# A change to a kernel

A Trainium2 kernel in raw Bass. Each change is traced through the code before it is run; then its result is given, and at the end why.

## The inputs

From the reference program:

~~~python
D_MODEL = 1024
BATCH = 1
SEQ = 256
DEPTH = 2
DEC_BATCH = 8
DEC_SEQ = 1
PAST_LEN = 1024
PAGE_SIZE = 128
N_EVEN = (DEPTH + 1) // 2
N_ODD = DEPTH // 2
MIX_WIDTH = D_MODEL
CONV_CH = MIX_WIDTH // 2
CONV_GROUPS = 8
CONV_W = 3
SGU_CH = MIX_WIDTH // 2
SGU_GROUPS = 4
SGU_GROUP_CH = SGU_CH // SGU_GROUPS
CHUNK = 128
N_HEADS = 16
HEAD_DIM = MIX_WIDTH // N_HEADS
N_KV_HEADS = 4
GROUP = N_HEADS // N_KV_HEADS
ROPE_DIM = HEAD_DIM // 4
ROPE_THETA = 500000.0
IDX_HEADS = 8
IDX_DIM = 64
IDX_ROPE_DIM = IDX_DIM // 4
TOPK_MAX = 256
Q_BLOCK = 64
D_FF = 256 * ((8 * D_MODEL // 3 + 255) // 256)
N_EXPERTS = 8
TOP_K = 2
D_EXPERT = D_MODEL
ALPHA = (2 * DEPTH) ** 0.25
BETA = (8 * DEPTH) ** -0.25
LN_EPS = 1e-5
EVEN_IN = 3 * CONV_CH + 2 * SGU_CH
EVEN_SPLITS = [CONV_CH, 2 * CONV_CH, 3 * CONV_CH, 3 * CONV_CH + SGU_CH]
Q_END = N_HEADS * HEAD_DIM
K_END = Q_END + N_KV_HEADS * HEAD_DIM
V_END = K_END + N_KV_HEADS * HEAD_DIM
QI_END = V_END + IDX_HEADS * IDX_DIM
~~~

The reference program's inputs, by name, type and shape:

~~~text
x_prompt: float32 [1, 256, 1024]
x_sample: float32 [8, 1, 1024]
cache_k: float32 [1, 80, 128, 4, 64]
cache_v: float32 [1, 80, 128, 4, 64]
cache_kidx: float32 [1, 80, 128, 64]
state_conv: float32 [1, 8, 2, 512]
page_table: int32 [8, 8]
ln1_g: float32 [2, 1024]
ln1_b: float32 [2, 1024]
ln2_g: float32 [2, 1024]
ln2_b: float32 [2, 1024]
w_in_even: float32 [1, 1024, 2560]
conv_w: float32 [1, 3, 512]
sgu_ln_g: float32 [1, 512]
sgu_ln_b: float32 [1, 512]
sgu_w: float32 [1, 4, 128, 128]
sgu_b: float32 [1, 4, 128]
w_out_even: float32 [1, 1024, 1024]
ffn_w1: float32 [1, 1024, 2816]
ffn_w3: float32 [1, 1024, 2816]
ffn_w2: float32 [1, 2816, 1024]
w_in_odd: float32 [1, 1024, 2120]
w_out_odd: float32 [1, 1024, 1024]
router_w: float32 [1, 1024, 8]
router_b: float32 [1, 8]
moe_w1: float32 [1, 8, 1024, 1024]
moe_w3: float32 [1, 8, 1024, 1024]
moe_w2: float32 [1, 8, 1024, 1024]
~~~

## The kernel

This version passes the check below. Parts that the changes do not touch are left out, as marked.

~~~python
from contextlib import ExitStack
import numpy as np
import concourse.bass as bass
from concourse import mybir
F32 = mybir.dt.float32
I32 = mybir.dt.int32
U32 = mybir.dt.uint32
ALU = mybir.AluOpType
ACT = mybir.ActivationFunctionType
AX = mybir.AxisListType.X
P = 128
D = 1024
KD = D // P
TP, TS = 256, 8
T = TP + TS
# ... lines 16 to 19 left out
CAP = 96
WIDE = 128
ROUNDS = -(-(TP + TS) // CAP)
MAXP = NE + 2 * (TP + TS) // CAP
# ... lines 24 to 34 left out
V_LN1G, V_LN1B, V_LN2G, V_LN2B, V_SG, V_SB, V_CW, NVEC = 0, 16, 32, 48, 64, 68, 72, 84
QI, KI, KK, VV, QQ = 0, 4, 5, 7, 9
ROPED = [QI, QI + 1, QI + 2, QI + 3, KI, KK, KK + 1] + [QQ + c for c in range(KD)]
class Count:
    def __init__(self, sem):
        self.sem, self.base, self.k, self.phase = sem, 0, 0, 0
    def inc(self, ins, by=1):
        ins.then_inc(self.sem, by)
        self.k += by
        return self.base + self.k
    def enter(self, i, per):
        self.start, self.per = self.base + self.k, per
        self.base, self.k, self.phase = self.start + i * per, 0, self.start
    def leave(self, n):
        assert self.k == self.per, (self.k, self.per)
        self.base, self.k = 0, self.start + n * self.per
        self.phase = 0
def build(nc, x_prompt, x_sample, cache_k, cache_v, cache_kidx, state_conv, page_table,
# ... lines 53 to 57 left out
    with ctx:
# ... lines 59 to 61 left out
        def sem(name):
            return ctx.enter_context(nc.semaphore(name))
# ... lines 64 to 78 left out
        vec = sb("vec", [P, NVEC])
# ... lines 80 to 119 left out
        iotac = sb("iotac", [P, CAP])
# ... lines 121 to 124 left out
        ident = square[:, 0, :]
        rot = square[:, 1, :]
        swap = square[:, 2, :]
        before = square[:, 3, :]
        all1 = square[:, 4, :]
        ps = [ctx.enter_context(nc.psum_tensor(f"ps{i}", [P, 512], F32)) for i in range(8)]
# ... lines 131 to 146 left out
        S = [scr[:, 2048 + 1024 * i:3072 + 1024 * i].rearrange("p (u h s) -> p u h s", u=2, h=2) for i in range(2)]
# ... lines 148 to 175 left out
        xrow = flat(hT)[:, 0:3072].rearrange("p (t d) -> p t d", t=3)
        xgT = flat(hT)[:, 3072:4096]
        hTs = flat(hT)[:, 4096:5120].rearrange("p (t h q) -> p t h q", t=4, h=2)
        hmid = flat(yT)[:, 1024:2048].rearrange("p (t n) -> p t n", t=4)
        xg = flat(rw)[:, 0:D]
        orow = flat(yT)[:, 0:1024].rearrange("p (t n) -> p t n", t=4)
        sel = scr[:, 0:3 * CAP].rearrange("p (t s) -> p t s", t=3)
# ... lines 183 to 198 left out
        silug = silu[:].rearrange("p a t -> p (a t)")[:, 0:512].rearrange("p (a n) -> p a n", a=2)
        sgb = flat(hT)[:, 0:512].rearrange("p (g i) -> p g i", g=4)
        def slab(s, k, n):
            return slot[s][:, 0:k * n].rearrange("p (k n) -> p k n", k=k)
        consts_in, even_in, idx_in = sem("consts_in"), sem("even_in"), sem("idx_in")
        ident_in, xs_in, x_in = sem("ident_in"), sem("xs_in"), [sem(f"x_in{t}") for t in range(2)]
        first_in = sem("first_in")
        xs_t, xs_copied = sem("xs_t"), sem("xs_copied")
        slab_in = [sem(f"slab_in{s}") for s in range(NSLOT)]
        pool_consts, causal_w = sem("pool_consts"), sem("causal_w")
        group_done = sem("group_done")
        group_free = sem("group_free")
        silu_done = sem("silu_done")
        even_t, even_tc = sem("even_t"), sem("even_tc")
        sq_done = sem("sq_done")
        strips_done, part_done, rg_done = sem("strips_done"), sem("part_done"), sem("rg_done")
        fold_done, hid_done, biased = sem("fold_done"), sem("hid_done"), sem("biased")
        strip_ready = sem("strip_ready")
        stats_done, var_done, std_done = sem("stats_done"), sem("var_done"), sem("std_done")
        centred, x_ready = sem("centred"), sem("x_ready")
        vt_done, vt_copied = sem("vt_done"), sem("vt_copied")
        z_done, z_t, z_copied = sem("z_done"), sem("z_t"), sem("z_copied")
        rot_done, roped, cosd = sem("rot_done"), sem("roped"), sem("cosd")
        tok_t, tok_copied = sem("tok_t"), sem("tok_copied")
        dots_done, rel_done, rel_used = sem("dots_done"), sem("rel_done"), sem("rel_used")
        sc_clear = sem("sc_clear")
        lg_done, lg_read, exp_done = sem("lg_done"), sem("lg_read"), sem("exp_done")
        on_done, ot_done, own_done, own_read = sem("on_done"), sem("ot_done"), sem("own_done"), sem("own_read")
        pt_done, pt_copied, o_done, o_copied = sem("pt_done"), sem("pt_copied"), sem("o_done"), sem("o_copied")
        idx_done, mask_in, kiw_in = sem("idx_done"), sem("mask_in"), sem("kiw_in")
        ki_in, ki_t, ki_copied = sem("ki_in"), sem("ki_t"), sem("ki_copied")
        wrow_done, prep_done, qi_ready, wm_done = sem("wrow_done"), sem("prep_done"), sem("qi_ready"), sem("wm_done")
        sdots_done, srel_done, sscore_done, x_copied = sem("sdots_done"), sem("srel_done"), sem("sscore_done"), sem("x_copied")
        ge_done, tally_done, key_read = sem("ge_done"), sem("tally_done"), sem("key_read")
        qw_done = sem("qw_done")
        k_in = [[sem(f"k_in{i}{j}") for j in range(4)] for i in range(2)]
        v_in = [sem(f"v_in{i}") for i in range(2)]
        k_t, k_copied, k_mm = sem("k_t"), sem("k_copied"), sem("k_mm")
        smax_done, sexp_done = sem("smax_done"), sem("sexp_done")
        spt_done, spt_copied, sv_done, om_done = sem("spt_done"), sem("spt_copied"), sem("sv_done"), sem("om_done")
        so_t, so_done = sem("so_t"), sem("so_done")
        route_in, route_done, gate_e = sem("route_in"), sem("route_done"), sem("gate_e")
        xt_t, xt_copied, rows_stored = sem("xt_t"), sem("xt_copied"), sem("rows_stored")
        passes_stored = sem("passes_stored")
        wr_ready, wr_t, wr_copied = sem("wr_ready"), sem("wr_t"), sem("wr_copied")
# ... lines 244 to 250 stand in the diff
        gated, h_done, h_t, h_copied, o_free = sem("gated"), sem("h_done"), sem("h_t"), sem("h_copied"), sem("o_free")
        res_in = [sem(f"res_in{t}") for t in range(3)]
        zeros_ready, rows_cleared = sem("zeros_ready"), sem("rows_cleared")
        fvar, fstd, final_ready = sem("fvar"), sem("fstd"), sem("final_ready")
        even_stored, state_stored, kv_stored, y_stored = (
            sem("even_stored"), sem("state_stored"), sem("kv_stored"), sem("y_stored"))
        dchain, tchain = sem("dchain"), sem("tchain")
        block = ctx.enter_context(nc.Block())
        S_EIN, S_EOUT, S_UP, S_UPLAST = (0, 1, 2, 3, 4), (5, 0), (1, 2, 3, 4, 5), 0
        S_DOWN, S_OIN, S_OOUT = (1, 2, 3, 4), (5, None, 1, 2, 3), (4, 5)
        EIN_ORDER = (4, 1, 2, 3, 0)
        TURN = (4, 5, 7)
        G_EIN = KD // 2
        MIX_ORDER = ((0, 0), (1, 0), (0, 1), (1, 1), (1, 2), (0, 2), (1, 3), (0, 3))
        G_MIX = G_EIN + 16
        G_EOUT = G_MIX + 8
        G_UP = G_EOUT + KD
        G_DOWN = G_UP + 2 * KF
        G_OIN = G_DOWN + KD
        G_OOUT = G_OIN + 18
        kdim = "(k p) n -> p k n"
        THIN = 64
        def tiles_at(i):
            return (0, 3, 5, 7, 11, 13)[i] if isinstance(i, int) else 3 * i - 2
        def rows_at(i):
            return CAP * i if isinstance(i, int) and i < 4 else CAP * i + WIDE - CAP
        def moe_slab(s):
            if s < 4:
                return slot[s][:, :].rearrange("p (k w n) -> p k w n", k=2, w=2)
            return slab(s, 4, D)
        def up_views(s):
            v = slot[s][:, :].rearrange("p (w k n) -> p w k n", w=2, k=KD)
            return v[:, 0], v[:, 1]
        @block.sync
        def _(sp):
            last = [None] * NSLOT
            def slot_free(s, value):
                if last[s] is not None:
                    sp.wait_ge(group_done, last[s])
                last[s] = value
            def load(s, dst, src):
                sp.dma_start(dst, src).then_inc(slab_in[s], 16)
            sp.dma_start(ident, c_square[0]).then_inc(ident_in, 16)
            for t in range(2):
                sp.dma_start(xtok[:, t, :], x_prompt[0, P * t:P * t + P, :]).then_inc(x_in[t], 16)
# ... lines 296 to 388 left out
            def next_expert(i):
                e = sp.value_load(qlist[0:1, i:i + 1] if isinstance(i, int) else qlist[0:1, bass.ds(i, 1)],
# ... lines 391 to 414 left out
        def _(pool):
            pool.memset(ones[:], 1.0 / D).then_inc(pool_consts, 1)
            pool.memset(one8[:], 1.0).then_inc(pool_consts, 1)
            pool.iota(iota24[:], pattern=[[0, 3], [1, 8]], base=0, channel_multiplier=0,
                      allow_small_or_imprecise_dtypes=True).then_inc(pool_consts, 1)
            pool.iota(iotac[:], pattern=[[1, CAP]], base=1, channel_multiplier=0,
# ... lines 421 to 439 left out
            pool.affine_select(out=wsr, in_=wsr, pattern=[[0, 4], [-1, P]], compare_op=ALU.is_ge, fill=0.0,
                               base=0, channel_multiplier=1).then_inc(causal_w, 1)
# ... lines 442 to 512 left out
            for t in range(3):
                m = P if t < 2 else 8
                pool.wait_ge(xhat_done, t + 1)
                for k in range(2):
                    pool.indirect_dma_start(out=r_rows, out_offset=bass.IndirectOffsetOnAxis(
                                                ap=rowk[0:m, t, k:k + 1].bitcast(U32), axis=0),
                                            in_=xrow[0:m, t, :], in_offset=None).then_inc(rows_stored, 16)
            pool.wait_ge(rows_stored, 96)
            pool.dma_start(xg[0:CAP], r_rows[CAP:2 * CAP, :]).then_inc(xg_in, 16)
            def rows_of(i, n):
                return r_rows[rows_at(i):rows_at(i) + n, :] if isinstance(i, int) else r_rows[bass.ds(rows_at(i), n), :]
            def one_pass(i, nt, fetch=CAP):
                pool.wait_ge(xq_t, 2 * i + 4)
# ... lines 526 to 549 left out
        def _(pe):
# ... lines 551 to 553 left out
            def arrived(s, by=16):
                loads[s].k += by
                pe.wait_ge(slab_in[s], loads[s].base + loads[s].k)
            def bank():
                g = done.base + done.k
# ... lines 559 to 612 left out
            def turn_rows(c):
# ... lines 614 to 616 left out
                for t in range(3):
                    m = P if t < 2 else 8
                    mm = pe.transpose(ps[TURN[c % 3]][0:m, P * t:P * t + P], rT[:, c, P * t:P * t + m], ident)
# ... lines 620 to 628 left out
            for q in range(4):
                b = bank()
                for t in range(2):
                    if q == 0:
                        pe.wait_ge(x_in[t], 16)
                    for c in range(2):
                        mm = pe.transpose(b[:, 256 * c + P * t:256 * c + P * t + P],
                                          xtok[:, t, 256 * q + P * c:256 * q + P * c + P], ident)
# ... lines 637 to 644 left out
            for n, s in enumerate(S_EIN[0:4]):
# ... lines 646 to 651 left out
                if n == 1:
# ... lines 653 to 660 left out
                    for g in range(4):
                        mm = pe.transpose(ps[7][:, P * g:P * g + P], wsr[:, g, :], ident)
# ... lines 663 to 665 left out
                if n == 3:
                    pe.wait_ge(x_ready, 4)
                    pe.wait_ge(even_tc, 2)
                    for t in range(2):
                        for c in range(4):
                            mm = pe.transpose(ps[6 + t][:, P * c:P * c + P], hT[:, 16 + c, P * t:P * t + P], ident)
# ... lines 672 to 684 left out
            def tails():
                pe.wait_ge(z_done, 1)
                for c in range(4):
                    mm = pe.transpose(ps[6][0:10, P * c:P * c + P], zlast[:, c, :], ident)
                mm.then_inc(z_t, 1)
                for c in range(4):
                    mm = pe.transpose(ps[7][0:8, P * c:P * c + P], hT[:, 16 + c, TP:T], ident)
# ... lines 692 to 704 left out
            def up(s, by=32, first=False):
                arrived(s, by)
                for j in range(2):
                    for a, v in enumerate(up_views(s)):
                        ready = (lambda k: (x_ready, 4 + k + 1)) if first and j == 0 and a == 0 else None
# ... lines 710 to 714 left out
            for n, sl in enumerate(S_UP[1:] + S_UP + (S_UPLAST,)):
                up(sl, first=(n == 0))
# ... lines 717 to 720 left out
            for i in range(2):
                for pair in range(2):
# ... lines 723 to 725 left out
                    for j in range(2):
                        c = 4 * i + 2 * pair + j
                        first = (lambda k: (group_free, G_UP + 2 * k + 2)) if c == 0 else None
                        group(lambda k: slab(pr[k // 11], 11, 256)[:, k % 11, P * j:P * j + P],
                              lambda k: hT[:, k, :], KF, ready=first)
# ... lines 731 to 738 left out
                        for a in range(4):
                            mm = pe.transpose(ps[6 + c % 2][:, P * a:P * a + P], kiraw[:, c, P * a:P * a + P], ident)
# ... lines 741 to 760 left out
            def dots(u):
                t, c0 = u // 2, 2 * (u % 2)
                L = P * (t + 1)
# ... lines 764 to 820 left out
            for i in range(KD):
# ... lines 822 to 834 left out
                if i == 6:
# ... lines 836 to 838 left out
                    for t in range(2):
                        for c in range(4):
                            mm = pe.transpose(ps[5 + t][:, P * c:P * c + P], hT[:, KK + c, P * t:P * t + P], ident)
                    mm.then_inc(tok_t, 1)
                if i == 7:
                    pe.wait_ge(tok_copied, 2)
                    for c in range(4):
                        pe.transpose(ps[5][0:8, P * c:P * c + P], hT[:, KK + c, TP:T], ident)
# ... lines 847 to 852 left out
            def k_unit(n, jj, j):
# ... lines 854 to 858 left out
                for r in range(4):
                    mm = pe.transpose(ps[i % 2][:, P * r:P * r + P],
                                      kraw[n % 2][j][:, 256 * r + P * jj:256 * r + P * jj + P], ident)
# ... lines 862 to 870 left out
            def logits(u):
                t, c0 = u // 4, 2 * (u % 4)
                L = P * (t + 1)
# ... lines 874 to 887 left out
            def probs_t(u, half):
# ... lines 889 to 894 left out
                for c in range(2):
                    for k in range(nb):
                        mm = pe.transpose(ps[6][:, P * (c * nb + k):P * (c * nb + k) + P],
                                          S[u % 2][:, half, c, P * k:P * k + P], ident)
# ... lines 899 to 917 left out
            def heads_t(u):
                pe.wait_ge(on_done, u + 1)
                for c in range(2):
                    mm = pe.transpose(ps[7][:, 256 + P * c:256 + P * c + P], on[u % 2][:, P * c:P * c + P], ident)
# ... lines 922 to 977 left out
            for u in range(4, 8):
# ... lines 979 to 983 left out
                if u == 5:
                    pe.wait_ge(sexp_done, 1)
                    for a in range(2):
                        for r in range(4):
                            mm = pe.transpose(ps[2 + a][:, P * r:P * r + P],
                                              SS[:, 512 * a + P * r:512 * a + P * r + P], ident)
                    mm.then_inc(spt_done, 1)
                if u == 6:
                    pe.wait_ge(spt_copied, 2)
                    pe.transpose(ps[2][0:8, 0:P], SS[:, 1024:1032], ident).then_inc(spt_done, 1)
                if u == 7:
                    sample_values(1)
                values(u, 0)
                values(u, 1)
                if u == 6:
                    pe.wait_ge(spt_copied, 3)
                    sample_values(0)
            for par in range(2):
                pe.wait_ge(om_done, par + 1)
            for j in range(2):
                for par in range(2):
                    mm = pe.matmul(ps[0][:, 32 * j:32 * j + 32], om[par][:, P * j:P * j + P], pickq,
                                   start=(par == 0), stop=(par == 1))
            mm.then_inc(so_t, 1)
            heads_t(7)
            pe.wait_ge(so_done, 1)
            pe.wait_ge(o_copied, 8)
            for n, sl in enumerate(S_OOUT):
                arrived(sl, 64)
                for j in range(4):
                    c = 4 * n + j
                    group(lambda k: slab(sl, KD, 512)[:, k, P * j:P * j + P], y, KD)
                    if c:
                        turn_rows(c - 1)
                    if c == 5:
                        router(0)
            turn_rows(KD - 1)
            router(1).then_inc(l_done, 1)
            pe.wait_ge(l_copied, 1)
            for t in range(3):
                m = P if t < 2 else 8
                mm = pe.matmul(ps[6][0:m, 288 + 8 * t:296 + 8 * t], lsb[:, P * t:P * t + m], comb[:], start=True, stop=True)
            mm.then_inc(route_done, 1)
            def keep_busy(n):
                for _ in range(n):
                    pe.matmul(ps[2][:, 0:2 * P], ident, square[:, 1:3, :].rearrange("p a q -> p (a q)"), start=True, stop=True)
            keep_busy(9)
            pe.wait_ge(chosen, 1)
            for t in range(4):
                m = 8 if t == 2 else P
                out = ps[6][0:m, 320 + 8 * t:328 + 8 * t]
                last = min(t, 2)
                for k in range(last + 1):
                    mk = P if k < 2 else 8
                    w = before if k == t else all1
                    mm = pe.matmul(out, w[0:mk, 0:m], choice[0:mk, 2, k, :], start=(k == 0), stop=(k == last))
            mm.then_inc(counted, 1)
# ... lines 1041 to 1054 stand in the diff
                for a in range(2):
                    for c in range(4):
                        mm = pe.transpose(ps[a][:, cap * c:cap * c + cap], xg[0:cap, P * (4 * a + c):P * (4 * a + c) + P],
                                          square[0:cap, 0, 0:cap])
                    mm.then_inc(xq_t, 1)
            def one_pass(i, nt, after):
                base, cap = tiles_at(i), max(32 * nt, CAP)
                turned = (3, 7, 3) if nt < 4 else (2, 3, 2, 3)
                def hidden_t(t):
                    pe.wait_ge(h_done, base + (t + 1 if nt < 4 else max(t + 1, 3 + t % 2)))
                    if t >= 2:
                        pe.wait_ge(h_copied, base + t - 1)
                    for half in range(2):
                        mm = pe.transpose(ps[turned[t]][:, P * half:P * half + P], hmid[:, t, P * half:P * half + P], ident)
                    mm.then_inc(h_t, 1)
                def down(t, m):
                    if m % 4 == 0:
                        pe.wait_ge(h_copied, base + t + 1)
                    for j in range(4):
                        mm = pe.matmul(ps[4 + t][32 * j:32 * j + 32, 0:256],
# ... lines 1075 to 1082 stand in the diff
                        for j in range(4):
                            mm = pe.matmul(ps[t][32 * j:32 * j + 32, :].rearrange("p (w n) -> p w n", w=2),
                                           xgT[:, cap * k + 32 * t:cap * k + 32 * t + 32],
                                           moe_slab(k // 2)[:, k % 2, :, 256 * j:256 * j + 256],
                                           start=(k == 0), stop=(k == KD - 1))
                        if k == KD - 1:
                            mm.then_inc(w13_done, 1)
                    if k in (1, 3, 5):
                        mm.then_inc(k_used, 1)
                if not isinstance(i, int) or i:
                    pe.wait_ge(o_free, tiles_at(i))
                hidden_t(0)
                hidden_t(1)
                pe.wait_ge(xg_in, 16 * (i + 1))
                rows_t(after)
                arrived(4)
                for t in range(nt):
                    for m in range(4):
                        mm = down(t, m)
                    if t + 2 < nt:
                        hidden_t(t + 2)
                mm.then_inc(m_used, 1)
                arrived(5)
                for t in range(nt):
                    for m in range(4, KD):
                        mm = down(t, m)
                    mm.then_inc(w2_done, 1)
            one_pass(0, 3, CAP)
            one_pass(1, 2, CAP)
            one_pass(2, 2, WIDE)
            one_pass(3, 4, CAP)
            one_pass(4, 2, CAP)
            with pe.Fori(5, n) as i:
                for s in range(NSLOT):
                    loads[s].enter(i - 5, 32 if s < 4 else 16)
                one_pass(i, 3, CAP)
                for s in range(NSLOT):
                    loads[s].leave(n - 5)
        @block.scalar
        def _(act):
            act.dma_start(xstok, x_sample[:, 0, :]).then_inc(xs_in, 16)
            act.wait_ge(first_in, 16)
            act.dma_start(square[:, 1:5, :], c_square[1:5].rearrange("a p q -> p a q")).then_inc(consts_in, 16)
            norms, cen = [0], [0]
            def squares(n, src, ready):
                for c in range(n):
                    act.wait_ge(ready[0], ready[1] + c + 1)
                    act.activation(sqT[:, c, :], src[:, c, :], ACT.Square).then_inc(sq_done, 1)
            def ki_copy(b):
                act.wait_ge(ki_t, b + 1)
                act.copy(kiT[:, b], ps[6 + b % 2][:, :]).then_inc(ki_copied, 1)
            def open_norm(raw, scaled, g0, g, b, beside=None):
                act.mul(scaled[:, :, T], vec[:, g:g + KD], -1.0)
                act.copy(scaled[:, :, T + 1], vec[:, b:b + KD])
                for c in range(KD):
                    act.wait_ge(group_free, g0 + c + 1)
                    act.activation(sqT[:, c, :], raw[:, c, :], ACT.Square).then_inc(sq_done, 1)
                    act.activation(scaled[:, c, 0:T], raw[:, c, :], ACT.Identity,
                                   scale=vec[:, g + c:g + c + 1]).then_inc(rg_done, 1)
                    if beside:
                        beside(c)
            def norm(n, dst, src, g, b, between=None):
# ... lines 1145 to 1147 left out
                for c in range(n):
                    cen[0] += 1
                    act.wait_ge(centred, cen[0])
                    act.activation(dst[:, c, :], src[:, c, :], ACT.Identity, scale=vec[:, g + c:g + c + 1],
                                   bias=vec[:, b + c:b + c + 1]).then_inc(x_ready, 1)
# ... lines 1153 to 1176 left out
            open_norm(rT, xw, G_EOUT, V_LN1G, V_LN1B)
            norm(KD, rT, rT, V_LN1G, V_LN1B, between=lambda c: silus(c // 4) if c in (3, 7) else None)
# ... lines 1179 to 1188 left out
            def evac(i, dst):
                act.wait_ge(group_done, G_OIN + i + 1)
                act.copy(dst, ps[(G_OIN + i) % NB][:, 0:T]).then_inc(group_free, 1)
            def relus(u):
                L = P * (u // 2 + 1)
# ... lines 1194 to 1213 left out
            for i in range(KD):
# ... lines 1215 to 1224 left out
                if i == 3:
                    act.wait_ge(sscore_done, 1)
                    for e in range(2):
                        act.copy(X[:, 0:1024].rearrange("q (c e p) -> q e c p", c=4, e=2)[:, e],
                                 ps[5 + e][:, :].rearrange("q (c p) -> q c p", c=4)).then_inc(x_copied, 1)
                    act.copy(X[:, 1024:1032], ps[7][:, 272:280]).then_inc(x_copied, 1)
                if i == 6:
                    act.wait_ge(tok_t, 1)
                    for t in range(2):
                        act.copy(ktv[:, t, :], ps[5 + t][:, :]).then_inc(tok_copied, 1)
                if i == 7:
                    act.wait_ge(tok_t, 2)
                    act.copy(kvs[:], ps[5][0:8, :]).then_inc(tok_copied, 1)
                    act.copy(kit[:, 0:2, :], ps[6][:, 0:128].rearrange("p (t d) -> p t d", t=2)).then_inc(tok_copied, 1)
                    act.copy(kit[0:8, 2, :], ps[6][0:8, 128:192]).then_inc(tok_copied, 1)
            def k_copy(n, jj, j):
# ... lines 1241 to 1244 left out
                act.copy(KT[n % 2][:, j, jj, :], ps[i % 2][:, :]).then_inc(k_copied, 1)
            def exps(u, half):
                L = P * (u // 4 + 1)
                act.wait_ge(lg_read, 2 * u + half + 1)
                for c in range(2):
                    col = 4 * (u % 4) + 2 * c + half
                    row_ = S[u % 2][:, half, c, 0:L]
                    ins = act.activation(row_, row_, ACT.Exp, bias=stat[:, col:col + 1],
                                         accum_out=stat[:, 16 + col:17 + col])
                ins.then_inc(exp_done, 1)
            def probs_by_key(u, half):
# ... lines 1256 to 1260 left out
                act.copy(PT[v % 2][:, 0:n], ps[6][:, 0:n]).then_inc(pt_copied, 1)
            def heads_out(u):
                t, c0 = u // 4, 2 * (u % 4)
                act.wait_ge(ot_done, u + 1)
                act.copy(yT[:, c0:c0 + 2, P * t:P * t + P],
# ... lines 1266 to 1276 left out
                    heads_out(u - 1)
                k_copy(u, 0, 2)
                k_copy(u, 0, 3)
                probs_by_key(u, 0)
                k_copy(u, 1, 0)
                exps(u + 1, 0)
                probs_by_key(u, 1)
                k_copy(u, 1, 1)
                exps(u + 1, 1)
                k_copy(u, 1, 2)
                k_copy(u, 1, 3)
            exps(5, 0)
            exps(5, 1)
            for u in range(4, 8):
                probs_by_key(u, 0)
                heads_out(u - 1)
                probs_by_key(u, 1)
                if u < 6:
                    exps(u + 2, 0)
                    exps(u + 2, 1)
                if u == 4:
                    act.wait_ge(smax_done, 1)
                    act.activation(SS, SS, ACT.Exp, bias=sst[:, 2:3], accum_out=sst[:, 3:4]).then_inc(sexp_done, 1)
                if u == 5:
                    act.wait_ge(spt_done, 1)
                    for a in range(2):
                        act.copy(PTs[:, 4 * a:4 * a + 4, :].rearrange("p r q -> p (r q)"),
                                 ps[2 + a][:, :]).then_inc(spt_copied, 1)
                if u == 6:
                    act.wait_ge(spt_done, 2)
                    act.copy(PTs[0:8, 8, :], ps[2][0:8, 0:P]).then_inc(spt_copied, 1)
            heads_out(7)
            act.activation(tstd, eps[:, 0:1].to_broadcast([P, 3]), ACT.Sqrt)
            for c in range(KD):
                if c == KD - 1:
                    act.wait_ge(l_done, 1)
                    act.copy(lsb, ps[6][:, 0:T]).then_inc(l_copied, 1)
                act.wait_ge(xt_t, c + 1)
                act.copy(xrow[:, 0:2, P * c:P * c + P],
                         ps[TURN[c % 3]][:, 0:2 * P].rearrange("p (t d) -> p t d", t=2))
                act.copy(xrow[0:8, 2, P * c:P * c + P], ps[TURN[c % 3]][0:8, 2 * P:3 * P]).then_inc(xt_copied, 1)
            act.wait_ge(tvar_done, 3)
            act.activation(tstd, mv[:, :, 1], ACT.Sqrt, bias=eps[:, 0:1]).then_inc(tstd_done, 1)
            act.wait_ge(tscale_done, 1)
            act.wait_ge(xt_copied, KD)
            for t in range(3):
# ... lines 1323 to 1328 stand in the diff
            act.wait_ge(rows_cleared, 16)
            n = act.value_load(npass[0:1, 0:1], min_val=NE, max_val=MAXP)
            def one_pass(i, nt):
                base = tiles_at(i)
                turned = (3, 7, 3) if nt < 4 else (2, 3, 2, 3)
                for t in range(nt):
                    act.wait_ge(w13_done, base + t + 1)
                    if t >= 2:
                        act.wait_ge(h_done, base + t - 1)
                    act.activation(silug[:, t % 2, :], ps[t][:, 0:256], ACT.Silu).then_inc(gated, 1)
                for t in range(nt):
                    act.wait_ge(h_t, base + t + 1)
                    act.copy(hTs[:, t].rearrange("p h q -> p (h q)"), ps[turned[t]][:, 0:256]).then_inc(h_copied, 1)
            one_pass(0, 3)
            one_pass(1, 2)
            one_pass(2, 2)
            one_pass(3, 4)
            one_pass(4, 2)
            with act.Fori(5, n) as i:
                one_pass(i, 3)
            for t in range(3):
                m = P if t < 2 else 8
                act.wait_ge(fvar, t + 1)
                act.activation(fin[0:m, t, 14:15], fin[0:m, t, 13:14], ACT.Sqrt, bias=eps[0:m, 0:1]).then_inc(fstd, 1)
        @block.vector
        def _(dve):
            V = nc.vector
            chain = Count(dchain)
            free = Count(group_free)
            norms = [0]
            def mark(ins):
                return chain.inc(ins)
            def link(ins):
                dve.wait_ge(dchain, chain.inc(ins))
            def filled(ahead=0):
                dve.wait_ge(group_done, free.base + free.k + 1 + ahead)
                return ps[(free.phase + free.k + ahead) % NB]
            def residual(n, out, x):
                for c in range(n):
                    free.inc(V.scalar_tensor_tensor(out=out[:, c, :], in0=x[:, c, :], scalar=ALPHA,
                                                    in1=filled()[:, 0:T], op0=ALU.mult, op1=ALU.add))
            folds, parts = [0], [0]
            def fold_a(i, dst):
                b = filled()
                link(V.tensor_copy(fc[:, 2 * i:2 * i + 2], b[:, T:T + 2]))
                free.inc(V.scalar_tensor_tensor(out=dst, in0=mean[:], scalar=fc[:, 2 * i:2 * i + 1],
# ... lines 1375 to 1382 left out
            def open_norm(src, first, step):
# ... lines 1384 to 1391 left out
                fold_a(0, first)
# ... lines 1393 to 1396 left out
                fold_b(first)
# ... lines 1398 to 1403 left out
            def norm(n, src):
# ... lines 1405 to 1413 left out
                at = [mark(V.tensor_tensor(src[:, 0, :], src[:, 0, :], mean[:], ALU.subtract))]
# ... lines 1415 to 1421 left out
            for row in range(4):
                ins = V.memset(strip[32 * row:32 * row + 1, row % 2:row % 2 + 1], 1.0)
            ins.then_inc(strip_ready, 1)
# ... lines 1425 to 1440 left out
            V.tensor_copy(vec[:], ps[6][:, 0:NVEC])
# ... lines 1442 to 1451 left out
            per_k = lambda v: vec[:, v:v + KD].unsqueeze(2).to_broadcast([P, KD, NE])
            mark(V.tensor_tensor(wrx[:, :, 0:NE], wrt[:], per_k(V_LN1G + 8), ALU.mult))
            link(V.tensor_tensor(wrt[:], wrt[:], per_k(V_LN1B + 8), ALU.mult))
# ... lines 1455 to 1459 left out
            w_ = lambda j, c: vec[:, V_CW + 4 * j + c:V_CW + 4 * j + c + 1]
# ... lines 1461 to 1479 left out
            for t in range(2):
                ins = V.tensor_copy(vtok[:, t, :], ps[6 + t][:, :])
            ins.then_inc(vt_copied, 1)
# ... lines 1483 to 1524 left out
            for m in range(2, 20):
                silus.k += 1
                dve.wait_ge(silu_done, silus.base + silus.k)
                hidden(m, hT[:, m, :])
            for m in range(2):
                silus.k += 1
                dve.wait_ge(silu_done, silus.base + silus.k)
# ... lines 1532 to 1569 left out
            def weigh(u):
                t, c0 = u // 2, 2 * (u % 2)
                L = P * (t + 1)
                if u == 0:
                    dve.wait_ge(sc_clear, 2)
                for half in range(2):
                    v = 2 * u + half
                    dve.wait_ge(rel_done, v + 1)
                    for c in range(2):
                        wgt = wit[:, t, 2 * (c0 + c) + half:2 * (c0 + c) + half + 1]
                        ins = V.scalar_tensor_tensor(out=sc[:, t, 0:L], in0=rel[half][:, c, 0:L], scalar=wgt,
                                                     in1=sc[:, t, 0:L], op0=ALU.mult, op1=ALU.add)
                        if c == 0:
                            link(ins)
                    ins.then_inc(rel_used, 1)
                    dve.wait_ge(rel_used, v + 1)
            def select(t, rounds):
                L = P * (t + 1)
# ... lines 1588 to 1637 left out
            for j in range(2):
                q = hT[:, QQ + 4 * j:QQ + 4 * j + 4, TP:T].rearrange("p x b -> p b x")
                for half, rows in ((0, lo), (1, hi)):
                    at = slice(16 + 8 * j + 4 * half, 20 + 8 * j + 4 * half)
                    ins = V.tensor_copy(qw[rows, j, :, at], q[rows])
            ins.then_inc(qw_done, 1)
            def masked_logits(u):
                t = u // 4
                L = P * (t + 1)
# ... lines 1647 to 1728 left out
            for j in range(2):
                ins = V.tensor_copy(yT[:, 4 * j:4 * j + 4, TP:T],
                                    ps[0][:, 32 * j:32 * j + 32].rearrange("p (b g) -> p g b", b=8))
            ins.then_inc(so_done, 1)
            def part(c):
                dve.wait_ge(xt_copied, c + 1)
                for t in range(3):
                    m = P if t < 2 else 8
                    ins = V.bn_stats(bnp[0:m, t, 6 * c:6 * c + 6], xrow[0:m, t, P * c:P * c + P])
                ins.then_inc(part_read, 1)
# ... lines 1739 to 1778 left out
            V.tensor_tensor(choice[:, 2], choice[:, 0], choice[:, 1], ALU.add).then_inc(chosen, 1)
            dve.wait_ge(counted, 1)
            mark(V.scalar_tensor_tensor(out=place[:, 0:2, :], in0=ps[6][:, 320:336].rearrange("p (t e) -> p t e", t=2),
                                        scalar=1.0, in1=choice[:, 2, 0:2, :], op0=ALU.add, op1=ALU.mult))
            link(V.scalar_tensor_tensor(out=place[0:8, 2, :], in0=ps[6][0:8, 336:344],
                                        scalar=1.0, in1=choice[0:8, 2, 2, :], op0=ALU.add, op1=ALU.mult))
            V.tensor_tensor(sel, iotac[:].unsqueeze(1).to_broadcast([P, 3, CAP]),
                            place[:, :, 0:1].to_broadcast([P, 3, CAP]), ALU.is_equal).then_inc(sel_ready, 1)
            by_tile = lambda a: a.unsqueeze(1).to_broadcast([P, 3, NE])
            counts = ps[6][:, 344:352]
            link(V.scalar_tensor_tensor(out=keyed, in0=iota8, scalar=-1.0 / 16, in1=counts, op0=ALU.mult, op1=ALU.add))
            link(V.memset(keyed[:, 0:1], -1.0))
            link(V.tensor_tensor(larger, keyed.unsqueeze(1).to_broadcast([P, NE, NE]),
                                 keyed.unsqueeze(2).to_broadcast([P, NE, NE]), ALU.is_gt))
            link(V.tensor_reduce(out=rank, in_=larger, axis=AX, op=ALU.add))
            mark(V.tensor_scalar(wide32, rank, 0.0, float(WIDE - CAP), ALU.is_equal, ALU.mult))
            mark(V.tensor_scalar(basew, rank, float(CAP), float(4 * CAP + WIDE - CAP - 1), ALU.mult, ALU.add))
            link(V.tensor_scalar(thin32, rank, 4.0, float(CAP - THIN), ALU.is_ge, ALU.mult))
            link(V.memset(thin32[:, 0:1], 0.0))
            mark(V.tensor_scalar(sixth, rank, 6.0, float(WIDE), ALU.is_ge, ALU.mult))
            link(V.scalar_tensor_tensor(out=basew, in0=wide32, scalar=-1.0 - CAP / (WIDE - CAP), in1=basew,
                                        op0=ALU.mult, op1=ALU.add))
            link(V.tensor_tensor(basew, basew, sixth, ALU.add))
            mark(V.scalar_tensor_tensor(out=basew, in0=thin32, scalar=-1.0 - 7 * CAP / (CAP - THIN), in1=basew,
                                        op0=ALU.mult, op1=ALU.add))
            link(V.tensor_tensor(slack, wide32, thin32, ALU.subtract))
            mark(V.tensor_tensor(beyond, place[:], by_tile(slack), ALU.subtract))
            link(V.tensor_tensor(keyed, counts, slack, ALU.subtract))
            mark(V.tensor_scalar(over_f[:, 0:8], keyed, float(CAP), None, ALU.is_gt))
            link(V.tensor_scalar(over_f[:, 8:16], keyed, 2.0 * CAP, None, ALU.is_gt))
            link(V.tensor_tensor_scan(over_p, over_f, over_f, 0.0, ALU.add, ALU.bypass))
            V.tensor_scalar(npass[:], over_p[0:1, 15:16], float(NE), None, ALU.add).then_inc(passes_ready, 1)
            link(V.memset(basew[:, 0:1], -1.0))
            mark(V.tensor_tensor(tmp8[:], place[:], by_tile(basew), ALU.add))
            link(V.tensor_tensor(far2, slack, basew, ALU.add))
            link(V.scalar_tensor_tensor(out=far1, in0=over_p[:, 0:8], scalar=float(CAP), in1=far2,
                                        op0=ALU.mult, op1=ALU.subtract))
            link(V.tensor_tensor(far2, over_p[:, 8:16], over_p[:, 0:8], ALU.subtract))
            mark(V.tensor_scalar(far1, far1, 7.0 * CAP + (WIDE - CAP) - CAP - 1.0, None, ALU.add))
            link(V.tensor_scalar(far2, far2, float(CAP), float(-CAP), ALU.mult, ALU.add))
            for far, first in ((far1, CAP + 1.0), (far2, 2.0 * CAP + 1.0)):
                link(V.scalar_tensor_tensor(out=tmp8b[:], in0=beyond, scalar=first, in1=by_tile(far),
                                            op0=ALU.is_ge, op1=ALU.mult))
                link(V.tensor_tensor(tmp8[:], tmp8[:], tmp8b[:], ALU.add))
            for k in range(2):
                link(V.tensor_tensor(tmp8b[:], tmp8[:], choice[:, k], ALU.mult))
# ... lines 1825 to 1830 stand in the diff
                                        op0=ALU.mult, op1=ALU.add))
            link(V.scalar_tensor_tensor(out=late[0:1], in0=thin32[0:1], scalar=-7.0 / (CAP - THIN), in1=late[0:1],
                                        op0=ALU.mult, op1=ALU.add))
            mark(V.tensor_scalar(at_pass[:, 0:8], late[0:1], 5.0, None, ALU.add))
            link(V.scalar_tensor_tensor(out=at_pass[:, 8:24], in0=over_p[0:1], scalar=8.0, in1=over_f[0:1],
                                        op0=ALU.add, op1=ALU.mult))
            link(V.memset(at_pass[:, 0:1], 0.0))
            link(V.tensor_tensor(match, at_pass.unsqueeze(1).to_broadcast([1, 16, 24]),
                                 iotac[0:1, 0:16].unsqueeze(2).to_broadcast([1, 16, 24]), ALU.is_equal))
# ... lines 1840 to 1854 stand in the diff
            mark(V.tensor_tensor(gate[:, 3, :], gate[:, 2, :], gate[:, 1, :], ALU.mult))
            dve.wait_ge(rows_stored, 96)
            dve.wait_ge(gb_in, 64)
            for a, (op0, op1) in enumerate(((ALU.mult, ALU.mult), (ALU.mult, ALU.add))):
                for t in range(3):
                    m = P if t < 2 else 8
                    mine, wide_ = xrow[0:m, t, :], gbc[a][0:m]
                    mark(V.scalar_tensor_tensor(out=mine, in0=(mine, wide_)[a], scalar=ALPHA, in1=(wide_, mine)[a],
                                                op0=op0, op1=op1))
                dve.wait_ge(dchain, chain.k)
            def one_pass(i, nt, after):
                base = tiles_at(i)
                for t in range(nt):
                    dve.wait_ge(gated, base + t + 1)
                    V.tensor_tensor(hmid[:, t, :], silug[:, t % 2, :], ps[t][:, 256:512], ALU.mult).then_inc(h_done, 1)
                rows_by_channel((0, 1), 2 * i + 2, after)
                dve.wait_ge(rows_stored, 96 + 64 * i)
                for t in range(nt):
                    dve.wait_ge(w2_done, base + t + 1)
                    V.tensor_copy(orow[:, t, :], ps[4 + t][:, 0:256]).then_inc(o_free, 1)
            one_pass(0, 3, CAP)
            one_pass(1, 2, CAP)
            one_pass(2, 2, WIDE)
            one_pass(3, 4, CAP)
            one_pass(4, 2, CAP)
            dve.wait_ge(passes_ready, 1)
            n = dve.value_load(npass[0:1, 0:1], min_val=NE, max_val=MAXP)
            with dve.Fori(5, n) as i:
                one_pass(i, 3, CAP)
            tail = Count(tchain)
            then = lambda ins: dve.wait_ge(tchain, tail.inc(ins))
            def centre(t):
                m = P if t < 2 else 8
                a, b = res[0:m, t, 0, :], res[0:m, t, 1, :]
                dve.wait_ge(res_in[t], 32)
                then(V.scalar_tensor_tensor(out=a, in0=a, scalar=gate[0:m, 2, t:t + 1], in1=xrow[0:m, t, :],
                                            op0=ALU.mult, op1=ALU.add))
                then(V.scalar_tensor_tensor(out=a, in0=b, scalar=gate[0:m, 3, t:t + 1], in1=a,
                                            op0=ALU.mult, op1=ALU.add))
                for h in range(2):
                    ins = V.bn_stats(fin[0:m, t, 6 * h:6 * h + 6], a[:, 512 * h:512 * h + 512])
                then(ins)
                V.bn_aggr(fin[0:m, t, 12:14], fin[0:m, t, 0:12]).then_inc(fvar, 1)
                dve.wait_ge(fvar, t + 1)
                then(V.scalar_tensor_tensor(out=a, in0=a, scalar=fin[0:m, t, 12:13], in1=cache[0:m, 0:D],
# ... lines 1900 to 1910 left out
def constants():
# ... lines 1912 to 1935 left out
    for half in range(2):
# ... lines 1937 to 1944 left out
    first = (row % 16).astype(np.uint32) << np.uint32(28)
    first = np.where(row % 16 >= 8, first ^ np.uint32(0x80000000), first ^ np.uint32(0xFFFFFFFF)).astype(np.uint32)
    tail[:, 137] = np.where(row % 16 == 0, np.float32(-3e38), first.view(np.float32))
# ... lines 1948 to 1963 left out
def kernel(**inputs):
# ... lines 1965 to 1971 left out
    scratch = [nc.dram_tensor(name, shape, F32, kind="Internal").ap()
               for name, shape in (("r_rows", ((MAXP + 3) * CAP, D)),)]
# ... lines 1974 to 1978 left out
~~~

## The check

Each version is built for the chip and then run in the instruction-level simulator with its race detector on. The run must end, and the outputs must be finite and agree with the reference within bounds. A version can fail by a data race, a semaphore race, a deadlock, NaN or inf, wrong values, a read of memory that it has not written, or a refusal by the build. The simulator fills memory that was never written with NaN and refuses most reads of bytes that still belong to an earlier tile.

## Change 1, to the kernel above

~~~diff
--- before.py
+++ after.py
@@ -244,7 +244,7 @@
         part_read, tvar_done, tstd_done, tscale_done = sem("part_read"), sem("tvar_done"), sem("tstd_done"), sem("tscale_done")
         l_done, l_copied, xhat_done = sem("l_done"), sem("l_copied"), sem("xhat_done")
         chosen, counted, passes_ready = sem("chosen"), sem("counted"), sem("passes_ready")
-        sel_ready, sel_done, cur_ready = sem("sel_ready"), sem("sel_done"), sem("cur_ready")
+        sel_ready, sel_done, sel_copied = sem("sel_ready"), sem("sel_done"), sem("sel_copied")
         xg_in, rowk_ready, gb_in = sem("xg_in"), sem("rowk_ready"), sem("gb_in")
         list_ready, xq_t, xq_copied = sem("list_ready"), sem("xq_t"), sem("xq_copied")
         k_used, m_used, w13_done, w2_done = sem("k_used"), sem("m_used"), sem("w13_done"), sem("w2_done")
@@ -1041,14 +1041,20 @@
             keep_busy(2)
             pe.wait_ge(sel_ready, 1)
             pe.wait_ge(xhat_done, 3)
-            for a in range(2):
-                for c in range(4):
-                    for t in range(3):
-                        m = P if t < 2 else 8
-                        mm = pe.matmul(ps[(3, 7)[a]][:, CAP * c:CAP * c + CAP],
-                                       xrow[0:m, t, P * (4 * a + c):P * (4 * a + c) + P], sel[0:m, t, :],
+            for u in range(3):
+                for t in range(3):
+                    m = P if t < 2 else 8
+                    for j in range(4):
+                        mm = pe.matmul(ps[(3, 3, 7)[u]][32 * j:32 * j + 32, 256 * (u % 2):256 * (u % 2) + 256],
+                                       sel[0:m, t, 32 * u:32 * u + 32], xrow[0:m, t, 256 * j:256 * j + 256],
                                        start=(t == 0), stop=(t == 2))
-                mm.then_inc(xq_t, 1)
+                if u:
+                    mm.then_inc(sel_done, 1)
+            for u in range(3):
+                pe.wait_ge(sel_copied, (1, 1, 2)[u])
+                for half in range(2):
+                    mm = pe.transpose(ps[4 + half][:, P * u:P * u + P], hmid[:, u, P * half:P * half + P], ident)
+            mm.then_inc(xq_t, 2)
             pe.wait_ge(passes_ready, 1)
             n = pe.value_load(npass[0:1, 0:1], min_val=NE, max_val=MAXP)
             def rows_t(cap):
@@ -1075,8 +1081,11 @@
                                        hTs[:, t, m % 2, 32 * (m // 2):32 * (m // 2) + 32],
                                        moe_slab(4 + m // 4)[:, m % 4, 256 * j:256 * j + 256], start=(m == 0), stop=(m == KD - 1))
                     return mm
-                pe.wait_ge(xq_copied, 2 * i + 2)
+                first = isinstance(i, int) and i == 0
+                pe.wait_ge(xq_copied, 1 if first else 2 * i + 2)
                 for k in range(KD):
+                    if first and k == KD // 2:
+                        pe.wait_ge(xq_copied, 2)
                     if k % 2 == 0:
                         arrived(k // 2, 32)
                     for t in range(nt):
@@ -1323,6 +1332,10 @@
                 m = P if t < 2 else 8
                 act.activation(xrow[0:m, t, :], xrow[0:m, t, :], ACT.Identity, scale=tscale[0:m, t:t + 1],
                                bias=nbias[0:m, t:t + 1]).then_inc(xhat_done, 1)
+            for a in range(2):
+                act.wait_ge(sel_done, a + 1)
+                act.copy(hmid[:, 2 * a:(2, 3)[a], :].rearrange("p u n -> p (u n)"),
+                         ps[(3, 7)[a]][:, 0:(512, 256)[a]]).then_inc(sel_copied, 1)
             act.wait_ge(route_in, 1)
             act.activation(gate[:, 1, :], gate[:, 0, :], ACT.Exp).then_inc(gate_e, 1)
             act.wait_ge(passes_ready, 1)
@@ -1825,6 +1838,22 @@
                 link(V.tensor_reduce(out=rowf[:, k, :], in_=tmp8b[:], axis=AX, op=ALU.add))
                 ins = V.tensor_copy(rowk[:, :, k], rowf[:, k, :])
             ins.then_inc(rowk_ready, 1)
+            def rows_by_channel(banks, base, cap):
+                for a in range(2):
+                    dve.wait_ge(xq_t, base + a + 1)
+                    for c in range(4 * a, 4 * a + 4):
+                        ins = V.tensor_scalar(xgT[:, cap * c:cap * c + cap], ps[banks[a]][:, cap * (c % 4):cap * (c % 4) + cap],
+                                              vec[:, V_LN1G + 8 + c:V_LN1G + 9 + c], vec[:, V_LN1B + 8 + c:V_LN1B + 9 + c],
+                                              ALU.mult, ALU.add)
+                    ins.then_inc(xq_copied, 1)
+            dve.wait_ge(xq_t, 2)
+            for c in range(KD):
+                ins = V.tensor_scalar(xgT[:, CAP * c:CAP * c + CAP].rearrange("p (u s) -> p u s", u=3),
+                                      ps[4 + c % 2][:, 0:3 * P].rearrange("p (u j s) -> p j u s", u=3, j=4)[:, c // 2],
+                                      vec[:, V_LN1G + 8 + c:V_LN1G + 9 + c], vec[:, V_LN1B + 8 + c:V_LN1B + 9 + c],
+                                      ALU.mult, ALU.add)
+                if c % 4 == 3:
+                    ins.then_inc(xq_copied, 1)
             link(V.scalar_tensor_tensor(out=late[0:1], in0=wide32[0:1], scalar=-1.0 / (WIDE - CAP), in1=rank[0:1],
                                         op0=ALU.mult, op1=ALU.add))
             link(V.scalar_tensor_tensor(out=late[0:1], in0=sixth[0:1], scalar=1.0 / WIDE, in1=late[0:1],
@@ -1840,15 +1869,6 @@
             link(V.tensor_tensor(match, match, iota24[0:1, :].unsqueeze(1).to_broadcast([1, 16, 24]), ALU.mult))
             link(V.tensor_reduce(out=listed, in_=match, axis=AX, op=ALU.add))
             V.tensor_copy(qlist[:], listed).then_inc(list_ready, 1)
-            def rows_by_channel(banks, base, cap):
-                for a in range(2):
-                    dve.wait_ge(xq_t, base + a + 1)
-                    for c in range(4 * a, 4 * a + 4):
-                        ins = V.tensor_scalar(xgT[:, cap * c:cap * c + cap], ps[banks[a]][:, cap * (c % 4):cap * (c % 4) + cap],
-                                              vec[:, V_LN1G + 8 + c:V_LN1G + 9 + c], vec[:, V_LN1B + 8 + c:V_LN1B + 9 + c],
-                                              ALU.mult, ALU.add)
-                    ins.then_inc(xq_copied, 1)
-            rows_by_channel((3, 7), 0, CAP)
             dve.wait_ge(gate_e, 1)
             link(V.tensor_scalar(gate[:, 2, :], gate[:, 1, :], 1.0, None, ALU.add))
             link(V.reciprocal(gate[:, 2, :], gate[:, 2, :]))
~~~

### Trace

1. The hunks, in order.
 - Semaphore list: `cur_ready` becomes `sel_copied`, so the count is unchanged.
 - PE gather: 36 matmuls with `sel` stationary write ps[3] (u=0, 1) and ps[7] (u=2), with `sel_done` +1 after u=1 and after u=2. Six transposes of `hmid` go to ps[4], ps[5], then `xq_t` +2.
 - PE `one_pass`: pass 0 waits `xq_copied` 1, then 2 at k=4.
 - ACT: two copies ps[3]/ps[7] → `hmid`, `sel_copied` +1 each, before `route_in`.
 - DVE: `rows_by_channel` is defined earlier. Its first call becomes eight `tensor_scalar`s from ps[4]/ps[5] into `xgT`, moved ahead of the `late`/`match` work.

2. Do the gather indices land? For u=0, j=0..3, `ps[3][32j+s, n]` = sum over tokens of `sel[token, s] * xrow[token, 256j+n]`, which is slot s, channel 256j+n. u=1 uses columns 256:512. u=2 takes slots 64..95 to ps[7] columns 0:256. Each stationary operand is [m,32] and each moving one [m,256]; the output is [32,256] at start partition 32j, a legal column tile. For t=2, m=8 on both operands. All 96 slots are covered.

3. Does `start=(t == 0)` clear an open sum? The order is u, then t, then j. At u=0, t=0, four starts hit four different quadrants. The Trainium skill's PSUM page makes the zero region the bank times the written quadrants, so j=1 leaves j=0 alone. At u=1 the starts clear the bits of ps[3] columns 0:256, but those sums are finished and their data stays. Different column tiles may share a bank, and all row tiles begin at partition 0. Closed by the nesting.

4. ACT copies. a=0: `hmid[:, 0:2, :]`, 512 elements, from `ps[3][:, 0:512]`, after `sel_done` 1, which the last u=1 matmul raises. a=1: `hmid[:, 2:3, :]`, 256 elements, from ps[7], after `sel_done` 2. Matmuls complete in program order (Trainium skill, TensorE page), so value 1 covers every u=0 and u=1 write. PE is in ps[7] while ACT reads ps[3], and in ps[4]/ps[5] while ACT reads ps[7]. No bank is shared, and all 128 partitions read were written.

5. Transposes. u=0, half=0 reads `hmid[:, 0, 0:128]` after `sel_copied` 1; u=1 waits for 1 too, and copy a=0 wrote both. u=2 waits 2. The output is `ps[4+half][n, 128u + 32j + s]` = slot 32u+s, channel 256j+128half+n. The channel block is c = 2j+half. The DVE takes `ps[4 + c % 2]` and `[:, c // 2]` of the (u j s) split, so half=c%2 and j=c//2. For c=5 that is ps[5], j=2: channels 640..767, block 5. The output is `xgT[:, 96c + 32u + s]`, shape [P,3,32] on both sides. The scalars are the c-th columns of the same gain and bias. Each transpose fills 128 fp32 columns; the furthest is 384, inside the bank.

6. Are ps[4], ps[5], ps[7], ps[3] free when first written? ps[4], ps[5], ps[7] last held `turn_rows` output in the printed lines, read by ACT into `xrow`. ACT waits `xt_copied` KD before its `xhat_done` increments, and PE waits `xhat_done` 3 first. ps[3] was already the gather's bank behind the same wait; an `o_proj` group there would have been drained by the residual, which feeds `rT` and `turn_rows`. `keep_busy` touches ps[2], and the DVE reads counts in ps[6], which the new code avoids.

7. Later writers of those banks. `hidden_t(0)` of pass 0 writes ps[3] after `h_done`, which needs `gated`, an ACT increment after both copies. `down` writes ps[4] after `h_copied`, which follows `h_done` from the DVE, later than its ps[4]/ps[5] reads. It is incremented by an in-order engine after them, and each of the reads is covered by the `xq_copied` 2 wait on PE at k=4. Closed.

8. `xq_t` and `xq_copied` counts. `mm.then_inc(xq_t, 2)` gives 0→2 on one instruction. The DVE waits 2, so all six transposes are done. In pass 0, `rows_t(after)` makes 3 and 4; the DVE waits 3 and 4 through `rows_by_channel((0, 1), 2, ...)`; Pool waits 2·0+4 = 4. Pass 1 reaches 6, with Pool at 6. `xq_copied`: c=3 gives 1, c=7 gives 2. PE reads blocks 0..3 after 1 and blocks 4..7 after 2. Pass 1 waits 4, reached by pass 0's two increments. In the Fori, `isinstance(i, int)` is false, so `first` is false and 2i+2 remains.
 Is +2 from a compute instruction legal? The Trainium skill's key constraints say compute semaphores step by 1, which could be read as a rule; `Count.inc` has a general `by`, but no printed call uses it. A small doubt remains.

9. Is there a cycle of waits? PE needs `sel_ready` (DVE, much earlier) and `xhat_done` 3 (ACT, after `tscale_done`, earlier on the DVE). ACT then needs `sel_done` from PE. PE needs `sel_copied` from ACT, and the DVE needs `xq_t` 2 from PE. PE waits `passes_ready` only after `xq_t`, and the DVE raises it earlier. `list_ready` is now later than the gather, but nothing printed before `xq_t` waits for it; `rowk_ready` still precedes the new code. ACT's `route_in` wait comes after its copies, so `gate_e` is merely delayed. No cycle.

10. `hmid` = `flat(yT)[:, 1024:2048]`. Who used those bytes? The output projection reads `y`; ACT has since waited `xt_t` 8, raised by PE after all groups, so those reads are over. Writers `heads_out` (ACT itself) and the `so_done` copy (DVE, seen through PE) are also earlier. The next write is the DVE's `hmid[:, t, :]` of pass 0, after `xq_t` 2, hence after PE's transposes and through them ACT's copies.
 Could an unprinted alias be alive there, such as `gbc`, the zero source or the DVE's routing temporaries? In the passing code `hmid` was first written in pass 0, after `gb_in` and ACT's `rows_cleared` wait; now it is written before both. The views at lines 183 to 198 are left out, so this cannot be decided.

11. `xgT` = `flat(hT)[:, 3072:4096]`, beside `xrow` (0:3072) and `hTs` (4096:5120); 768 columns are used. The write moves ahead of `late`, `at_pass` and `match`. If one of those lived in `xgT`, it would matter; their views are left out too. The printed neighbours do not overlap. The moved block adds nothing to `dchain`, and the following `link` still counts its own increments exactly.

12. `cur_ready` disappears. No printed line uses it, and neither removed nor added lines do. `sel_done` existed and has no other printed user, so its values 1 and 2 have only the two PE increments.

13. Weighing: indices, bank lifetimes, semaphore counts and wait order all close. The riskiest new access is ACT's early write into `hmid`; on the printed uses it closes by `act.wait_ge(xt_t, c + 1)` at c=7 before it and `dve.wait_ge(xq_t, 2)` after it. What remains is an unprinted alias of `yT`, which would appear as a data race, and the +2 increment. The forecast is a pass.

Verdict before the run: it passes the check (chance of passing: 77 in 100).

### Result

The version passed the check. It also gave the right result on a Trainium2 chip.

## Why change 1 passed

A near version failed with a data race:

~~~text
PsumBankConflict: PSUM bank conflict (core 0): PE WRITE(ps0) and the earlier DVE READ(ps0) both use PSUM bank 0, partitions 0-31, and nothing orders them: the earlier instruction is DVE instruction #518 and engine PE is only synchronized with DVE instructions through #515.
[cut]
~~~

From that version to this one:

~~~diff
--- before.py
+++ after.py
@@ -1054,5 +1054,5 @@
                 pe.wait_ge(sel_copied, (1, 1, 2)[u])
                 for half in range(2):
-                    mm = pe.transpose(ps[half][:, P * u:P * u + P], hmid[:, u, P * half:P * half + P], ident)
+                    mm = pe.transpose(ps[4 + half][:, P * u:P * u + P], hmid[:, u, P * half:P * half + P], ident)
             mm.then_inc(xq_t, 2)
             pe.wait_ge(passes_ready, 1)
@@ -1082,8 +1082,9 @@
                                        moe_slab(4 + m // 4)[:, m % 4, 256 * j:256 * j + 256], start=(m == 0), stop=(m == KD - 1))
                     return mm
-                pe.wait_ge(xq_copied, 2 * i + 1)
+                first = isinstance(i, int) and i == 0
+                pe.wait_ge(xq_copied, 1 if first else 2 * i + 2)
                 for k in range(KD):
-                    if k == KD // 2:
-                        pe.wait_ge(xq_copied, 2 * i + 2)
+                    if first and k == KD // 2:
+                        pe.wait_ge(xq_copied, 2)
                     if k % 2 == 0:
                         arrived(k // 2, 32)
@@ -1849,5 +1850,5 @@
             for c in range(KD):
                 ins = V.tensor_scalar(xgT[:, CAP * c:CAP * c + CAP].rearrange("p (u s) -> p u s", u=3),
-                                      ps[c % 2][:, 0:3 * P].rearrange("p (u j s) -> p j u s", u=3, j=4)[:, c // 2],
+                                      ps[4 + c % 2][:, 0:3 * P].rearrange("p (u j s) -> p j u s", u=3, j=4)[:, c // 2],
                                       vec[:, V_LN1G + 8 + c:V_LN1G + 9 + c], vec[:, V_LN1B + 8 + c:V_LN1B + 9 + c],
                                       ALU.mult, ALU.add)
~~~

The easiest place to break is pass 0's early start. PE waits only for `xq_copied` 1, raised at c=3, so its k=0..3 matmuls write ps[0], ps[1], ps[2] while the DVE still handles c=4..7. The line that keeps this legal is the DVE source `ps[4 + c % 2]`, with the transposes into `ps[4 + half]`: the remaining reads are in ps[4] and ps[5]. The first write to ps[4] is in `down`, which follows `pe.wait_ge(xq_copied, 2)` at k=4.

The near version read `ps[c % 2]`, so c=4 and c=6 still read ps[0] after the first increment. Its message fits exactly: PE is synchronized through #515, likely c=3, and the conflicting read #518 is then c=6, three instructions later.

The near version also waited `2 * i + 1` in every pass. `rows_by_channel((0, 1), ...)` keeps reading ps[1] after that value, while the t=1 matmuls write ps[1]. The passing version waits `2 * i + 2` wherever `first` is false; a failure there was not run. The rule, from the message and the Trainium skill's PSUM page, is that two engines need an order per bank and quadrant, even for different columns.

The trace in hindsight. The forecast was right. Steps 7 and 8 carry it: step 8 shows blocks 0..3 ready at `xq_copied` 1 and 4..7 at 2, and that `2i+2` stays for later passes; step 7 puts the first later write to ps[4] behind value 2. Neither says outright that the k=0..3 matmuls write ps[0..2] during the DVE's reads of ps[4] and ps[5], and step 13 ranks `hmid` as riskiest instead. Steps 10 and 11 rested on left-out views of `yT` and `hT`; the pass shows no checked conflict there. The doubt in step 8 about `then_inc(xq_t, 2)` is settled: it built, passed the check and gave the right result on the chip.

To carry over. When a wait is split so that a consumer starts on half of the data, list the PSUM banks the producer still reads for the other half and compare them with the banks the consumer writes before the second wait.
